# A change to a kernel

A Trainium2 kernel in Tile. Each change is traced through the code before it is run; then its result is given, and at the end why.

## The reference

~~~python
import numpy as np
def setup_inputs():
    batch, seq_len, in_dim, out_dim = 16, 2048, 256, 256
    rank = 16
    return {
        "x": np.random.randn(batch, seq_len, in_dim).astype(np.float32),
        "W": np.random.randn(in_dim, out_dim).astype(np.float32) * 0.02,
        "lora_A": np.random.randn(in_dim, rank).astype(np.float32) * 0.02,
        "lora_B": np.random.randn(rank, out_dim).astype(np.float32) * 0.02,
        "lora_E": np.random.randn(rank).astype(np.float32),
        "scale": np.float32(1.0),
    }
def reference(x: np.ndarray, W: np.ndarray, lora_A: np.ndarray, lora_B: np.ndarray,
              lora_E: np.ndarray, scale: float) -> np.ndarray:
    batch, seq_len, in_dim = x.shape
    out_dim = W.shape[1]
    x_flat = x.reshape(-1, in_dim)
    y = x_flat @ W
    lora_out = x_flat @ lora_A
    lora_out = lora_out * lora_E
    lora_out = lora_out @ lora_B
    y = y + scale * lora_out
    return y.reshape(batch, seq_len, out_dim).astype(np.float32)
import numpy as _np_drawn
_drawn = setup_inputs
def setup_inputs():
    _np_drawn.random.seed(8457646)
    return _drawn()
~~~

## The kernel

This version passes the check below.

~~~python
import concourse.bass as bass
import concourse.tile as tile
from concourse import mybir
PLAN = [16] + [32] * 5 + [16, 32, 32]
SLOTS = [16, 32, 32, 32, 32, 32]
LEAD = 6
AFTER = {2: [6, 7, 8]}
S, G = 8, 4
P = 128
FP32 = mybir.dt.float32
BF16 = mybir.dt.bfloat16
class Count:
    def __init__(self, nc, name):
        self.sem = nc.alloc_semaphore(name)
        self.total = 0
    def by(self, ins, n=1):
        self.total += n
        ins.then_inc(self.sem, n)
        return self.total
def kernel_body(tc, x, W, lora_A, lora_B, lora_E, scale, out):
    nc = tc.nc
    x_flat = x.flatten_outer_dims()
    out_flat = out.flatten_outer_dims()
    N, K = x_flat.shape
    M = out_flat.shape[1]
    R = lora_B.shape[0]
    KC = K // P
    assert K == M and sum(PLAN) * P == N
    starts = [sum(PLAN[:i]) * P for i in range(len(PLAN))]
    steps = [(i, r) for i, b in enumerate(PLAN) for r in range(0, b, S)]
    NS = len(steps)
    assert NS % 2 == 0
    def rows_of(flat, i):
        b, r0 = PLAN[i], starts[i]
        return flat[r0:r0 + b * P, :].rearrange("(p b) k -> p b k", b=b)
    def sbuf(name, shape, dt):
        return nc.alloc_sbuf_tensor(name, shape, dt).ap()
    def psum(name, shape, dt):
        return nc.alloc_psum_tensor(name, shape, dt).ap()
    slots = [sbuf(f"xy{s}", [P, rows, K], FP32) for s, rows in enumerate(SLOTS)]
    a_sb = sbuf("a_sb", [P, KC, R], FP32)
    e_sb = sbuf("e_sb", [R, 1], FP32)
    w_sb = sbuf("w_sb", [P, KC, M], FP32)
    b_sb = sbuf("b_sb", [R, M], FP32)
    b_bf = sbuf("b_bf", [R, M], BF16)
    ate = sbuf("ate", [R, KC, P], BF16)
    weff = sbuf("weff", [P, KC, M], BF16)
    ident = sbuf("ident", [P, P], FP32)
    xb = [sbuf(f"xb{k}", [P, S, K], BF16) for k in range(2)]
    words = [t[:, :, :].rearrange("p s k -> p (s k)").bitcast(FP32).rearrange("p (s w) -> p s w", s=S) for t in xb]
    xt = [sbuf(f"xt{k}", [P, S, P], FP32) for k in range(2)]
    pairs = [t[:, :, :].rearrange("p s t -> p (s t)").bitcast(BF16).rearrange("p (s t c) -> p s t c", s=S, c=KC) for t in xt]
    ps_xt = [psum(f"psum_xt{k}", [P, S, P], FP32) for k in range(2)]
    ps_y = [psum(f"psum_y{k}", [P, G, M], FP32) for k in range(2)]
    ps_at = ps_xt[1][:R, :KC, :]
    ps_aeb = ps_xt[1][:, S // 2:, :].rearrange("p s t -> p (s t)").rearrange("p (c m) -> p c m", c=KC)
    s_w, s_a, s_b, s_e = (Count(nc, f"s_{k}") for k in "wabe")
    s_ld = [Count(nc, f"s_ld{i}") for i in range(len(PLAN))]
    s_st = [Count(nc, f"s_st{i}") for i in range(len(PLAN))]
    s_id, s_set, s_v, s_t, s_m, s_y = (
        Count(nc, k) for k in ("s_id", "s_set", "s_v", "s_t", "s_m", "s_y"))
    can_t, can_m, can_y = (nc.alloc_semaphore(k) for k in ("can_t", "can_m", "can_y"))
    def slot(i):
        return slots[i % LEAD][:, :PLAN[i], :]
    def load(i):
        s_ld[i].by(nc.sync.dma_start(out=slot(i), in_=rows_of(x_flat, i)), 16)
    def store(i):
        s_st[i].by(nc.sync.dma_start(out=rows_of(out_flat, i), in_=slot(i)), 16)
    def spent(engine, count):
        engine.wait_ge(count.sem, count.total).then_inc(count.sem, -count.total)
    def take(sem):
        nc.tensor.wait_ge(sem, 1).then_inc(sem, -1)
    with tc.tile_critical(no_gpsimd_drain=True):
        s_w.by(nc.sync.dma_start(out=w_sb, in_=W.rearrange("(p c) m -> p c m", c=KC)), 16)
        s_a.by(nc.scalar.dma_start(out=a_sb, in_=lora_A.rearrange("(p c) r -> p c r", c=KC)), 16)
        s_b.by(nc.scalar.dma_start(out=b_sb, in_=lora_B), 16)
        s_e.by(nc.scalar.dma_start(out=e_sb, in_=lora_E[:, None]), 16)
        for i in range(LEAD):
            load(i)
    tc.close()
    tc.compile()
    s_id.by(nc.gpsimd.memset(ident, 0.0))
    nc.gpsimd.wait_ge(s_id.sem, 1)
    s_id.by(nc.gpsimd.affine_select(
        out=ident, in_=ident, compare_op=mybir.AluOpType.not_equal, fill=1.0, base=0,
        pattern=[[-1, P]], channel_multiplier=1))
    def rounded(t):
        i, r = steps[t]
        if r == 0:
            nc.vector.wait_ge(s_ld[i].sem, 16)
        nc.vector.tensor_copy(out=xb[t % 2], in_=slot(i)[:, r:r + S, :]).then_inc(can_t, 1)
    def copied(t):
        nc.vector.wait_ge(s_t.sem, t + 1)
        nc.vector.tensor_copy(out=xt[t % 2], in_=ps_xt[t % 2]).then_inc(can_m, 1)
    nc.vector.wait_ge(s_b.sem, 16)
    s_v.by(nc.vector.tensor_copy(out=b_bf, in_=b_sb))
    nc.tensor.wait_ge(s_a.sem, 16)
    nc.tensor.wait_ge(s_id.sem, 2)
    for c in range(KC):
        at_done = nc.tensor.transpose(ps_at[:, c, :], a_sb[:, c, :], ident)
    s_set.by(at_done)
    nc.vector.wait_ge(s_e.sem, 16)
    nc.vector.wait_ge(s_set.sem, 1)
    s_v.by(nc.vector.tensor_scalar(
        out=ate, in0=ps_at, scalar1=e_sb, scalar2=float(scale),
        op0=mybir.AluOpType.mult, op1=mybir.AluOpType.mult))
    nc.tensor.wait_ge(s_v.sem, 2)
    for c in range(KC):
        aeb_done = nc.tensor.matmul(ps_aeb[:, c, :], ate[:, c, :], b_bf, start=True, stop=True)
    s_set.by(aeb_done)
    rounded(0)
    nc.vector.wait_ge(s_w.sem, 16)
    nc.vector.wait_ge(s_set.sem, 2)
    s_v.by(nc.vector.tensor_add(out=weff, in0=w_sb, in1=ps_aeb))
    rounded(1)
    for t in range(NS):
        copied(t)
        if t + 2 < NS:
            rounded(t + 2)
    nc.vector.sem_inc(can_t, 1)
    def transposed(k):
        take(can_t)
        for j in range(S):
            done = nc.tensor.transpose(ps_xt[k][:, j, :], words[k][:, j, :], ident)
        done.then_inc(s_t.sem, 1)
    def multiplied(k):
        take(can_m)
        for h in range(S // G):
            take(can_y)
            for j in range(G):
                for c in range(KC):
                    done = nc.tensor.matmul(
                        ps_y[h][:, j, :], pairs[k][:, h * G + j, :, c], weff[:, c, :],
                        start=(c == 0), stop=(c == KC - 1))
            done.then_inc(s_m.sem, 1)
    transposed(0)
    nc.tensor.wait_ge(s_v.sem, 3)
    with nc.tensor.Fori(0, NS // 2):
        for k in range(2):
            transposed(1 - k)
            multiplied(k)
    s_t.total, s_m.total = NS + 1, NS * S // G
    nc.scalar.sem_inc(can_y, 2)
    n = 0
    for i, r in [(i, r + g) for i, r in steps for g in range(0, S, G)]:
        n += 1
        nc.scalar.wait_ge(s_m.sem, n)
        y = nc.scalar.copy(out=slot(i)[:, r:r + G, :], in_=ps_y[(n - 1) % 2])
        if r + G < PLAN[i]:
            y.then_inc(can_y, 1)
        else:
            done = s_y.by(y)
            if n < s_m.total:
                nc.scalar.wait_ge(s_y.sem, done)
                nc.scalar.sem_inc(can_y, 1)
            nc.sync.wait_ge(s_y.sem, done)
            store(i)
            for later in AFTER.get(i, []):
                nc.sync.wait_ge(s_st[later - LEAD].sem, 16)
                load(later)
    for count in [s_a, s_id]:
        spent(nc.tensor, count)
    spent(nc.tensor, s_v)
    for count in [s_b, s_e, s_w, s_set, s_t] + s_ld:
        spent(nc.vector, count)
    spent(nc.scalar, s_m)
    nc.tensor.wait_ge(can_y, 1).then_inc(can_y, -1)
    for count in [s_y] + s_st:
        spent(nc.sync, count)
_INS = ['x', 'W', 'lora_A', 'lora_B', 'lora_E', 'scale']
_OUTS = [((16, 2048, 256), 'float32')]
_NUMBERS = {'scale': 1.0}
def kernel(**inputs):
    import numpy as _np
    import concourse.bacc as _bacc
    import concourse.tile as _tile
    from concourse import mybir as _mybir
    from concourse.bass_utils import run_bass_kernel_spmd as _run
    nc = _bacc.Bacc("TRN2", target_bir_lowering=False, num_devices=1)
    arrays, args = {}, []
    for name in _INS:
        if name in _NUMBERS:
            args.append(_NUMBERS[name])
            continue
        a = _np.ascontiguousarray(inputs[name])
        if a.dtype.kind in "iu":
            a = a.astype(_np.int64)
        arrays[f"in_{name}_dram"] = a
        args.append(nc.dram_tensor(f"in_{name}_dram", a.shape, _mybir.dt.from_np(a.dtype), kind="ExternalInput").ap())
    for i, (shape, dtype) in enumerate(_OUTS):
        dt = _mybir.dt.from_np(_np.dtype(dtype))
        args.append(nc.dram_tensor(f"out_{i}_dram", shape, dt, kind="ExternalOutput").ap())
    with _tile.TileContext(nc) as tc:
        kernel_body(tc, *args)
    r = _run(nc, [arrays], core_ids=[0])
    got = tuple(r.results[0][f"out_{i}_dram"] for i in range(len(_OUTS)))
    return got[0]
~~~

## The check

Each version is built for the chip and then run in the instruction-level simulator with its race detector on. The run must end, and the outputs must be finite and agree with the reference within bounds. A version can fail by a data race, a semaphore race, a deadlock, NaN or inf, wrong values, a read of memory that it has not written, or a refusal by the build. The simulator fills memory that was never written with NaN and refuses most reads of bytes that still belong to an earlier tile. Tile gives a tile its slot at its first write; tiles of one tag take their slots in the order in which the code first writes them, while other ready work may be reordered; a deadlock over slots is found when the kernel is built.

## Change 1, to the kernel above

~~~diff
--- before.py
+++ after.py
@@ -9,6 +9,7 @@
 P = 128
 FP32 = mybir.dt.float32
 BF16 = mybir.dt.bfloat16
+I32 = mybir.dt.int32
 class Count:
     def __init__(self, nc, name):
         self.sem = nc.alloc_semaphore(name)
@@ -84,6 +85,30 @@
     s_id.by(nc.gpsimd.affine_select(
         out=ident, in_=ident, compare_op=mybir.AluOpType.not_equal, fill=1.0, base=0,
         pattern=[[-1, P]], channel_multiplier=1))
+    s_test = Count(nc, "s_test")
+    probe = sbuf("probe", [P, P], I32)
+    want = sbuf("want", [P, P], I32)
+    got = sbuf("got", [P, P], FP32)
+    s_test.by(nc.gpsimd.iota(probe, pattern=[[1, P]], base=0, channel_multiplier=P))
+    s_test.by(nc.gpsimd.iota(want, pattern=[[P, P]], base=0, channel_multiplier=1))
+    err = sbuf("err", [P, 1], FP32)
+    A = mybir.AluOpType
+    nc.vector.wait_ge(s_test.sem, 2)
+    for t in (probe, want):
+        s_test.by(nc.vector.tensor_scalar(out=t, in0=t, scalar1=18, scalar2=0x1235,
+                                          op0=A.logical_shift_left, op1=A.bitwise_or))
+    nc.tensor.wait_ge(s_test.sem, 4)
+    nc.tensor.wait_ge(s_id.sem, 2)
+    s_test.by(nc.tensor.transpose(ps_xt[0][:, 0, :], probe.bitcast(FP32), ident))
+    nc.vector.wait_ge(s_test.sem, 5)
+    s_test.by(nc.vector.tensor_copy(out=got, in_=ps_xt[0][:, 0, :]))
+    nc.vector.wait_ge(s_test.sem, 6)
+    s_test.by(nc.vector.tensor_tensor(out=want, in0=want, in1=got.bitcast(I32), op=A.bitwise_xor))
+    nc.vector.wait_ge(s_test.sem, 7)
+    s_test.by(nc.vector.tensor_scalar(out=got, in0=want, scalar1=0.0, scalar2=None, op0=A.not_equal))
+    nc.vector.wait_ge(s_test.sem, 8)
+    s_test.by(nc.vector.tensor_reduce(out=err, in_=got, axis=mybir.AxisListType.X, op=A.add))
+    nc.tensor.wait_ge(s_test.sem, 6)
     def rounded(t):
         i, r = steps[t]
         if r == 0:
@@ -111,7 +136,8 @@
     rounded(0)
     nc.vector.wait_ge(s_w.sem, 16)
     nc.vector.wait_ge(s_set.sem, 2)
-    s_v.by(nc.vector.tensor_add(out=weff, in0=w_sb, in1=ps_aeb))
+    nc.vector.wait_ge(s_test.sem, 9)
+    s_v.by(nc.vector.scalar_tensor_tensor(out=weff, in0=w_sb, scalar=err, in1=ps_aeb, op0=A.add, op1=A.add))
     rounded(1)
     for t in range(NS):
         copied(t)
@@ -161,7 +187,7 @@
     for count in [s_a, s_id]:
         spent(nc.tensor, count)
     spent(nc.tensor, s_v)
-    for count in [s_b, s_e, s_w, s_set, s_t] + s_ld:
+    for count in [s_b, s_e, s_test, s_w, s_set, s_t] + s_ld:
         spent(nc.vector, count)
     spent(nc.scalar, s_m)
     nc.tensor.wait_ge(can_y, 1).then_inc(can_y, -1)
~~~

### Trace

1. The diff in order.
 - `I32` is a new dtype name.
 - After `affine_select`: semaphore `s_test`, SBUF `probe`, `want` (int32 [128,128]), `got` (fp32 [128,128]) and `err` (fp32 [128,1]). Two gpsimd iotas, two vector shift/or ops, one transpose into `ps_xt[0][:, 0, :]`, then a vector copy, xor, not_equal and reduce. The tensor engine waits on `s_test` 4, `s_id` 2 and `s_test` 6.
 - `weff` is now made by `scalar_tensor_tensor` with `scalar=err`, behind a wait for `s_test` 9.
 - `s_test` joins the list of semaphores the vector engine brings back to zero.

2. Semaphore values. The iotas give 1 and 2, and vector waits for 2, which needs both. The two `tensor_scalar` ops give 3 and 4, and tensor waits for 4, which needs both of those too. The transpose gives 5, the copy 6, the xor 7, the not_equal 8, the reduce 9. Each vector step from the copy onward waits for exactly the previous value. The total recorded by `by` is 2+2+1+4 = 9, equal to the wait before `weff`.

3. Can the final clear overtake a waiter? `spent(nc.vector, s_test)` subtracts 9. Tensor's last wait on it is `nc.tensor.wait_ge(s_test.sem, 6)`, placed before the `ps_at` transposes. Vector later waits `s_set` 1 and 2, raised by tensor instructions after that wait, so tensor has passed it. gpsimd never waits on `s_test`. Closed.

4. Could the added waits deadlock? Vector first waits on the iotas, which depend on nothing beyond the gpsimd queue. That queue holds only `wait_ge(s_id.sem, 1)`, met by the memset. Tensor then needs value 4 and `s_id` 2, both reachable. Vector needs 5 from tensor, and tensor needs 6 from vector's copy. The later wait for 9 follows vector's own reduce. There is no cycle.

5. PSUM. `ps_xt[k]` is 8·128·4 = 4096 bytes, two banks. The test writes 512 bytes in the first bank of `ps_xt[0]`. Vector reads it after 5, and tensor goes on only after 6, so `transposed(0)` writes that bank after the read completed. `ps_at` and `ps_aeb` lie in `ps_xt[1]`. No two engines meet in a bank here.

6. Same-engine hazards on vector. The DRAIN does not order a read after a write on one engine, by the Trainium skill's VectorE page. The xor reads `got` after the wait for 6, and not_equal overwrites `got` after 7, when the xor has finished reading. The reduce waits for 8, and `err` as a pointer scalar is read after 9. The shift/or ops wait for both iotas and touch separate tensors. `want` is written at 4 and read after 6, ordered through tensor's wait for 4. All are closed by those waits.

7. Space. Slots: 176 rows · 1024 = 180224 bytes. The rest: 128 + 4 + 2048 + 1024 + 512 + 512 + 1024 + 512 + 8192 + 8192 = 22148. Total 202372; with 3·512 + 4 it is 203912 against about 208 KiB. It fits. The tensors and the semaphore are allocated after `tc.compile()`; the printed lines do not show whether this matters.

8. Operands. `scalar_tensor_tensor` reads `w_sb` in SBUF and `ps_aeb` in PSUM, one PSUM tensor input, both [128,2,256]. `err` is [128,1], and everything starts at partition 0. `probe.bitcast(FP32)` is the same size, 4 bytes to 4. Shift, or and xor act on raw bits for int32. not_equal on an int32 converts to fp32, and a nonzero integer stays nonzero.

9. Does the comparison agree for ordinary words? `probe[p, j]` = 128p + j and `want[p, j]` = 128j + p. The transpose yields `probe[j, p]` = 128j + p. At p=0, j=1: 128 on both sides. At p=127, j=127: 16383 on both. Both get the same shift and or, so exact movement gives `err` = 0.

10. What do these words mean as fp32? The index v has 14 bits and is shifted to bits 18..31. Bit 13 is the sign, bits 12..5 the exponent, bits 4..0 the top of the mantissa; the low mantissa is 0x1235, never zero. Exponent 255 occurs for v from 8160 to 8191 and from 16352 to 16383. That is 64 words, each a NaN: row 63 columns 96..127, row 127 columns 96..127. Exponent 0 likewise gives subnormals at v 0..31 and 8192..8223.

11. Can those NaNs reach fp32 operations? The shift/or ops write int32. The transpose reads them as fp32 through `probe.bitcast(FP32)`, the first float use. Its output carries NaN in `ps_xt[0]`, then `tensor_copy` writes fp32 `got` with NaN. Nothing masks them. The packed words of the passing kernel have a high half that is a bf16 of finite data, so they never had exponent 255.

12. Does exact movement save it? A PE transpose writes the input dtype uncast, so a pure move would keep the bits and leave `err` zero. If it is evaluated as the product with identity, NaN·0 is NaN: output rows 96..127 become NaN patterns throughout, the xor is nonzero, and `err` reaches about 126 or more there, ruining `weff`. A simulator that treats NaN as a sign of unwritten memory would stop on these operands even when the move is exact. Which holds is not printed, but NaN on the way is certain.

13. Weighing. Synchronisation, banks, space and operand rules close. The open matter is the 64 NaN words that the transpose and the copy take as fp32, on every schedule and before any output. The forecast is a stop on NaN at that transpose or copy. A pass needs a bit-exact move with no check on values along the way. Wrong values through `err` is the lesser alternative.

Verdict before the run: it produces NaN or inf (chance of passing: 36 in 100).

### Result

The version produced NaN or inf.

~~~text
NonfiniteError: psum_xt0 has 64 nan elements, 0.390625%
~~~

## Trying a fix

Step 10 found it: the 64 NaN elements in psum_xt0, 0.390625% of 16384, are its 64 words of exponent 255, moved without spreading. `scalar1=18` sets it off. The repair is to keep the 14-bit index out of the full exponent field while words stay distinct.

~~~diff
--- before.py
+++ after.py
@@ -96,5 +96,5 @@
     nc.vector.wait_ge(s_test.sem, 2)
     for t in (probe, want):
-        s_test.by(nc.vector.tensor_scalar(out=t, in0=t, scalar1=18, scalar2=0x1235,
+        s_test.by(nc.vector.tensor_scalar(out=t, in0=t, scalar1=16, scalar2=0x1235,
                                           op0=A.logical_shift_left, op1=A.bitwise_or))
     nc.tensor.wait_ge(s_test.sem, 4)
~~~

A shift by 16 puts the index in bits 16 to 29, above 0x1235. Bit 30 stays clear, so the exponent is at most 127 and no word is NaN or infinite. All 16384 words stay distinct with a nonzero low mantissa; bits 30 and 31 go untested. The 128 words with index below 128 are subnormal: flushing them would make `err` nonzero and spoil `weff`. The unspread NaN count suggests an exact move, so a pass is likely. Chance of passing: 87 in 100.

The patched version passed the check.

The patch cures the fault, and the pass bears out that no word is nonfinite. It also shows that the simulator does not flush the subnormal words: any mismatch would add at least 1 to a row of `weff`, whose weights are about 0.02, and give wrong values. The test gives up words with bit 30 or 31 set, so negative words too. The patched version was not run on a chip.

## Why change 1 failed

The rule is that values on the way must be finite too where an instruction such as this `tensor_copy` reads them as fp32, not only the outputs; it comes from the check, as the message shows by naming a PSUM tensor. Finite bf16 data in the high halves protected the vector `tensor_copy` in `copied`, which reads the transposes of `words` as fp32, before the change. The Trainium skill's PSUM page says that transposes write the input dtype uncast; whether NaN words keep every bit through the transpose and the copy on a chip is open (not run).

The trace in hindsight. The forecast was right, and by the real cause: steps 10 and 11 decided it and hold. Step 12 left open whether the transpose moves bits or multiplies. The result settles that for the simulator: a product would have made 32 · 128 = 4096 NaN elements, and 64 were counted. Whether `err` would have stayed zero with the NaN words was not run. Step 7's doubt about allocating after `tc.compile()` is settled by the patched version, which allocates in the same place and passes.

To carry over. When integer bit patterns are viewed as fp32 and a vector instruction such as this `tensor_copy` reads them so, work out over their whole range which of them fill the exponent field with ones; under this check none may.
